# A change to a kernel

A Trainium2 kernel in raw Bass. Each change is traced through the code before it is run; then its result is given, and at the end why.

## The inputs

From the reference program:

~~~python
D_MODEL = 1024
BATCH = 1
SEQ = 512
DEPTH = 1
CHUNK = 64
N_META = 16
N_PAD = CHUNK - N_META
EPS = 1e-6
SSD_EXPAND = 2
SSD_D_INNER = SSD_EXPAND * D_MODEL
SSD_HEAD_DIM = 64
SSD_N_HEADS = SSD_D_INNER // SSD_HEAD_DIM
SSD_N_GROUPS = 8
SSD_HEADS_PER_GROUP = SSD_N_HEADS // SSD_N_GROUPS
SSD_D_STATE = 128
SSD_CONV_W = 4
SSD_CONV_DIM = SSD_D_INNER + 2 * SSD_N_GROUPS * SSD_D_STATE
SC_WIDTH = D_MODEL
SC_CONV_W = 3
N_BRANCH = 2
PEER_HEADS = 8
PEER_N_KEYS = 128
PEER_N_EXPERTS = PEER_N_KEYS * PEER_N_KEYS
PEER_D_KEY = 256
PEER_HALF = PEER_D_KEY // 2
PEER_TOPK = 16
PEER_BLOCK = CHUNK
PROJ_SIZES = (
    SSD_D_INNER,
    SSD_D_INNER,
    SSD_N_GROUPS * SSD_D_STATE,
    SSD_N_GROUPS * SSD_D_STATE,
    SSD_N_HEADS,
    SC_WIDTH,
    SC_WIDTH,
    SC_WIDTH,
    N_BRANCH * D_MODEL,
)
PROJ_TOTAL = sum(PROJ_SIZES)
MIX_WIDTH = D_MODEL
ATTN_WIDTH = MIX_WIDTH // 2
N_HEADS = 8
HEAD_DIM = ATTN_WIDTH // N_HEADS
POOL_WIDTH = MIX_WIDTH - ATTN_WIDTH
def setup_inputs(seed=0):
    out = dict(first_inputs(seed))
    for name, value in second_inputs(seed + 1).items():
        if name != "x":
            out[name + "_2"] = value
    return out
def setup_inputs(seed=0):
    import zlib
    import numpy as np
    out = dict(_drawn_inputs(seed))
    spreads = {}
    factors = {'ssd_conv_b': 3.663, 'ssd_d': 12.163, 'ssd_norm': 3.027, 'ln_ffn': 3.686}
    for name, (base, spread) in spreads.items():
        noise = np.random.default_rng([zlib.crc32(name.encode()), seed]).standard_normal(out[name].shape)
        drawn = base * np.exp(spread * noise) if base else spread * noise
        out[name] = __import__('jax').numpy.asarray(drawn.astype(out[name].dtype))
    for name, factor in factors.items():
        out[name] = (out[name] * factor).astype(out[name].dtype)
    return out
~~~

## The kernel

This version passes the check below. Parts that the changes do not touch are left out, as marked.

~~~python
from contextlib import ExitStack
import numpy as np
import concourse.bass as bass
from concourse import mybir
F32 = mybir.dt.float32
U32 = mybir.dt.uint32
ALU = mybir.AluOpType
ACT = mybir.ActivationFunctionType
AX = mybir.AxisListType
MUL, ADD, SUB = ALU.mult, ALU.add, ALU.subtract
T = 512
NT = 4
META = 16
L = META + T
WSLOT = 3072
G = 8
NEG = -3.0e38
class Queue:
    def __init__(self, sem, chain):
        self.sem, self.chain, self.n, self.items, self.seen = sem, chain, 0, [], {}
        self.cost = 0.0
        self.stream, self.tail, self.base = "main", {}, None
    def waits(self, after):
        need = {}
        def walk(x):
            if x is None:
                return
            if isinstance(x, tuple) and len(x) == 2 and isinstance(x[1], int):
                s, v = x
                if need.get(id(s), (s, 0))[1] < v:
                    need[id(s)] = (s, v)
            else:
                for y in x:
                    walk(y)
        walk(after)
        for k, (s, v) in need.items():
            if self.seen.get(k, 0) < v:
                self.seen[k] = v
                self.items.append(("wait", s, v))
    def __call__(self, fn, *after, mark=True):
        if self.chain:
            back = self.tail.get(self.stream, 0) if self.base is None else self.base
            if back:
                after = after + ((self.sem, back),)
        self.waits(after)
        if mark:
            self.n += 1
            self.tail[self.stream] = self.n
            self.items.append(("op", fn, self.sem, 1))
            return (self.sem, self.n)
        self.items.append(("op", fn, None, 0))
        return None
    def last(self):
        return (self.sem, self.tail.get(self.stream, 0) if self.chain else self.n)
    def apart(self, to=None):
        self.base = self.tail.get(self.stream, 0) if to is None else to
    def together(self):
        self.base = None
    def emit(self, eng):
        for it in self.items:
            if it[0] == "wait":
                eng.wait_ge(it[1], it[2])
            else:
                ins = it[1](eng)
                if it[2] is not None:
                    ins.then_inc(it[2], it[3])
class Lane:
    def __init__(self, sem):
        self.sem, self.n = sem, 0
    def start(self, queue, fn, *after):
        queue.waits((after, (self.sem, self.n) if self.n else None))
        self.n += 16
        queue.items.append(("op", fn, self.sem, 16))
        return (self.sem, self.n)
def b3(ap, n):
    return ap.unsqueeze(2).to_broadcast([ap.shape[0], ap.shape[1], n])
def bmid(ap, n):
    return ap.unsqueeze(1).to_broadcast([ap.shape[0], n, ap.shape[1]])
VEC = {}
# ... lines 80 to 84 left out
NVEC = _o
CON = {"ident": (0, 128), "ut": (128, 256), "sl": (256, 384), "neg": (384, 512), "ones": (512, 640),
       "iota": (640, 656), "rc": (656, 720)}
NCON = 720
NW = 3
NR = 8
ASPLIT = ((0, 2), (2, 4))
BSPLIT = ((0, 2), (2, 3), (3, 4))
EW = 1.3
VW = 1.5
SX = 1.6
def build(nc, A, out):
    ctx = ExitStack()
    with ctx:
        sem = lambda n: ctx.enter_context(nc.semaphore(n))
        sbx = lambda cx, n, s, d=F32: cx.enter_context(nc.sbuf_tensor(n, s, d))
        sb = lambda n, s, d=F32: sbx(ctx, n, s, d)
        V, S, P, Gp, D = (Queue(sem("s_dve"), True), Queue(sem("s_act"), True), Queue(sem("s_pe"), False),
                          Queue(sem("s_pool"), True), Queue(sem("s_sp"), False))
# ... lines 104 to 106 left out
        C = {k: con[:, a:b] for k, (a, b) in CON.items()}
        W = {k: vec[:, a:b] for k, (a, b) in VEC.items()}
# ... lines 109 to 119 left out
        junk = sb("junk", [128, 1024])
        eidx = sb("eidx", [128, NT, 128], U32)
        gate = sb("gate", [128, NT, 128])
        ring = [sb(f"ring{i}", [128, 1024]) for i in range(NR)]
        u2 = sb("u2", [128, 1024])
# ... lines 125 to 132 left out
        bank = [ctx.enter_context(nc.psum_tensor(f"ps{i}", [128, 512], F32)) for i in range(8)]
        bfree = [None] * 8
        wlane, wfree, wn = [lane(f"wl{i}") for i in range(NW)], [None] * NW, [0]
        rl, rf = [lane(f"rl{i}") for i in range(NR)], [None] * NR
        turn = {"lo": 0, "hi": 0}
        def take(which="lo"):
            i = turn[which] % 4 + (4 if which == "hi" else 0)
            turn[which] += 1
            return i, bfree[i]
        def fence():
            return [q.last() for q in (V, S, P) if q.n]
        def weights(src, n, *after):
            i = wn[0] % NW
            wn[0] += 1
            tok = wlane[i].start(D, lambda e: e.dma_start(wr[i][:, 0:n], src), wfree[i], after)
            return i, wr[i], tok
        def size(ap):
            n = 1
            for x in ap.shape[1:]:
                n *= x
            return n
        def mm(o, l, r, start, stop, *after, mark=False):
            P.cost += max(64, size(r)) / 600.0
            return P(lambda e: e.matmul(o, l, r, start=start, stop=stop, skip_group_check=True), *after, mark=mark)
        def tr(o, i, idn, *after, mark=False):
            P.cost += 0.12
            return P(lambda e: e.transpose(o, i, idn), *after, mark=mark)
        def vts(o, i, a, b, o0, o1=None, *after):
            V.cost += 0.07 + size(i) / 1500.0
            return V(lambda e: e.tensor_scalar(o, i, a, b, o0, **({} if o1 is None else {"op1": o1})), *after)
        def vtt(o, a, b, op, *after):
            V.cost += 0.07 + size(a) / 960.0
            return V(lambda e: e.tensor_tensor(o, a, b, op), *after)
        def stt(o, a, s, b, op0, op1, *after):
            V.cost += 0.07 + size(a) / 960.0
            return V(lambda e: e.scalar_tensor_tensor(out=o, in0=a, scalar=s, in1=b, op0=op0, op1=op1), *after)
        def act(o, i, f, *after, **kw):
            return S(lambda e: e.activation(o, i, f, **kw), *after)
        def copy(o, i, *after):
            V.cost += 0.07 + size(i) / 960.0
            return V(lambda e: e.tensor_copy(o, i), *after)
        def mset(o, v, *after):
            return V(lambda e: e.memset(o, v), *after)
        def recip(o, i, *after):
            return V(lambda e: e.reciprocal(o, i), *after)
        def red(o, i, op, *after):
            V.cost += 0.07 + size(i) / 960.0
            return V(lambda e: e.tensor_reduce(o, i, AX.X, op), *after)
        def top8(v8, i8, x, drop, *after):
            V.cost += (3 if drop else 2) * (0.1 + size(x) / 960.0)
            V(lambda e: e.max(v8, x), *after)
            r = V(lambda e: e.max_index(i8, v8, x))
            if drop:
                r = V(lambda e: e.match_replace(out=x, in_to_replace=v8, in_values=x, imm_value=NEG))
            return r
        def load(name, o, src, *after):
            return lane(name).start(D, lambda e: e.dma_start(o, src), *after)
        def store(ln, o, src, *after):
            return ln.start(S, lambda e: e.dma_start(o, src), *after)
        def rsqrt(o, ss, tmp, inv_n, *after):
            v, a = tmp
            t = vts(v, ss, inv_n, 1e-6, MUL, ADD, *after)
            t = act(a, v, ACT.Ln, t)
            t = act(a, a, ACT.Exp, scale=-0.5)
            vtt(o, a, a, MUL, t)
            vtt(o, o, v, MUL)
            vts(o, o, -0.5, 1.5, MUL, ADD)
            return vtt(o, o, a, MUL)
        def softplus(o, x, tmp, *after):
            e, w, l = tmp
            vts(l, x, -1.0, None, MUL, None, *after)
            t = vtt(l, l, x, ALU.min)
            t = act(e, l, ACT.Exp, t)
            t = vts(w, e, 1.0, None, ADD, None, t)
            t = act(l, w, ACT.Ln, t)
            vts(w, w, -1.0, None, ADD, None, t)
            vts(o, w, 0.0, None, ALU.is_equal)
            vtt(l, l, o, ADD)
            vtt(w, w, o, ADD)
            recip(w, w)
            vtt(l, l, w, MUL)
            vtt(l, l, e, MUL)
            vts(o, x, 0.0, None, ALU.max)
            return vtt(o, o, l, ADD)
        def merge(*streams):
            live = [[0.0, s, x] for s, x in streams if s is not None]
            while live:
                one = min(live, key=lambda x: x[0])
                p, v = P.cost, V.cost
                if next(one[1], None) is None:
                    live.remove(one)
                    continue
                one[0] += max(P.cost - p, V.cost - v) + one[2]
                yield True
        t_con = load("l_con", con[:], A["con"])
        t_vec = load("l_vec", vec[:], A["vec"])
        t_x = [load(f"l_x{t}", h2[:, t, :], A["x"][128 * t:128 * t + 128, :]) for t in range(2)]
        t_wdt = load("l_wdt", wdt[:], A["wdt"])
        got = {}
        def mixer(t0, t1):
# ... lines 233 to 236 left out
            chunks = ([(0, 16, None)] if m0 else []) + [(m0 + 128 * c, 128, c) for c in range(nt)]
            nc_ = len(chunks)
            f = fence()
            with ExitStack() as pa:
# ... lines 241 to 272 left out
                mset(sm[:], 1.0, f)
                for q, (src, w_, col, tk) in enumerate(srcs):
                    tt = act(junk[0:w_, :], src, ACT.Square, f, tk, V.last(), P.last() if P.n else None,
                             accum_out=sm[0:w_, q:q + 1])
                rsqrt(sm[:, 8:12], sm[:, 0:4], (sm[:, 16:20], sm[:, 24:28]), 1.0 / 1024, tt)
                for q, (src, w_, col, tk) in enumerate(srcs):
                    tk = vts(junk[0:w_, :], src, sm[0:w_, 8 + q:9 + q], None, MUL, None, P.last() if P.n else None)
                    for kk in (0, 4):
                        i, fr = take()
                        for k in range(kk, kk + 4):
                            m = tr(bank[i][:, (k - kk) * 128:(k - kk) * 128 + w_], junk[0:w_, k * 128:(k + 1) * 128],
                                   ident[0:w_, 0:w_], fr, tk, t_con, mark=(k == kk + 3))
                        S.apart()
                        for k in range(kk, kk + 4):
# ... lines 287 to 291 left out
                if m0:
                    ta = act(aneg[:], W["alog"], ACT.Exp, t_vec)
                    vts(aneg[:], aneg[:], -1.0, None, MUL, None, ta)
                mset(dt[:], 0.0)
                i, fr = take()
                for c, (col, w_, _) in enumerate(chunks):
                    for k in range(8):
                        m = mm(bank[i][0:w_, 32 * c:32 * c + 32], uT[:, k, col:col + w_], wdt[:, 32 * k:32 * k + 32],
                               k == 0, k == 7, tu, fr, t_wdt, mark=(k == 7))
                for c, (col, w_, _) in enumerate(chunks):
                    td = vtt(dt[0:w_, c, :], bank[i][0:w_, 32 * c:32 * c + 32], W["dtb"][0:w_, :], ADD, m)
                bfree[i] = td
                dflat, aflat = dt[:].rearrange("p c h -> p (c h)"), av[:].rearrange("p c h -> p (c h)")
                softplus(aflat, dflat, [x[:] for x in sp])
                copy(dflat, aflat)
                ta = vtt(av[:], dt[:], bmid(aneg[:], nc_), MUL)
                i, fr = take()
                for c, (col, w_, _) in enumerate(chunks):
                    mm(bank[i][0:w_, 32 * c:32 * c + 32], ut[0:w_, 0:w_], av[0:w_, c, :], c == 0, True, ta, fr)
                for c, (col, w_, _) in enumerate(chunks):
                    m = mm(bank[i][:, 256 + 32 * c:288 + 32 * c], ones[0:w_, :], av[0:w_, c, :], False, True, mark=True)
                mset(te[:], 0.0)
                for c, (col, w_, _) in enumerate(chunks):
                    copy(ac[0:w_, c, :], bank[i][0:w_, 32 * c:32 * c + 32], m)
                    t1 = vtt(te[0:w_, c, :], bank[i][0:w_, 256 + 32 * c:288 + 32 * c], ac[0:w_, c, :], SUB)
                for c, (col, w_, _) in enumerate(chunks):
                    act(ea[0:w_, c, :], ac[0:w_, c, :], ACT.Exp, t1)
                    act(te[0:w_, c, :], te[0:w_, c, :], ACT.Exp)
                    t_dec = act(et[:, c, :], bank[i][:, 256 + 32 * c:288 + 32 * c], ACT.Exp)
                bfree[i] = t_dec
                yield True
                f_y = fence()
                def conv_in(hst, width):
                    b = cnt[0] % 3
                    cnt[0] += 1
                    if m0:
                        tk = mset(xp[b][:, 0:width], 0.0, xpf[b])
                    else:
                        tk = copy(xp[b][:, 0:width], hst, xpf[b])
                    return b, xp[b], tk
                def short_units(j):
                    k_ = {}
                    def product(s_):
                        if s_ == 2:
                            k_["w"] = weights(A["wsc"][j], 3072)
                        wi, w, tw = k_["w"]
                        off = m0 if s_ == 0 else 0
                        i, fr = take()
                        for k in range(8):
                            m = mm(bank[i][:, 0:n - off], w[:, k * 384 + s_ * 128:k * 384 + s_ * 128 + 128],
                                   uT[:, k, off:n], k == 0, k == 7, fr, tw, tu, mark=(k == 7))
                        if s_ == 0:
                            wfree[wi] = m
                        k_[s_] = (i, m)
                    def keep_x():
                        i, m = k_[2]
                        bfree[i] = k_["x"] = act(xs_[:], bank[i][:, 0:n], ACT.Copy, m, got.get("xs_"), f)
                    def times():
                        i, m = k_[1]
                        b, x, _ = conv_in(hsc[:, j, :], 2)
                        bfree[i] = got["xs_"] = vtt(x[:, 2:2 + n], bank[i][:, 0:n], xs_[:], MUL, k_["x"], m)
                        copy(hsc[:, j, :], x[:, n:n + 2])
                        sw, cv = W["scw"], tmpy[:, 0:nr]
                        vts(cv, x[:, m0:m0 + nr], sw[:, 3 * j:3 * j + 1], None, MUL)
                        for k in (1, 2):
                            xpf[b] = stt(cv, x[:, m0 + k:m0 + k + nr], sw[:, 3 * j + k:3 * j + k + 1], cv, MUL, ADD)
                    def finish():
                        i, m = k_[0]
                        bfree[i] = vtt(scT[:, j, :], bank[i][:, 0:nr], tmpy[:, 0:nr], MUL, m)
# ... lines 361 to 367 left out
                    def product(s_):
                        if s_ in (0, 3):
                            k_["w"] = weights(A["wg"][g, s_ // 3], 3072)
                        wi, w, tw = k_["w"]
                        so = 128 * s_ if s_ < 3 else 0
                        i, fr = take()
                        for k in range(8):
                            m = mm(bank[i][:, 0:n], w[:, k * 384 + so:k * 384 + so + 128], uT[:, k, :], k == 0, k == 7,
                                   fr, tw, tu, mark=(k == 7))
                        if s_ == 2:
                            wfree[wi] = m
                        k_[s_] = (i, m)
# ... lines 380 to 394 left out
                    def smooth(s_):
                        k_["xc"] = act(xg[:, s_, :], xg[:, s_, :], ACT.Silu, k_[("v", s_)],
                                       bias=W["convb"][:, 4 * g + s_:4 * g + s_ + 1])
                    def z_product():
                        wi, w, tw = k_["w"]
                        i, fr = take()
                        for c in range(nt):
                            for k in range(8):
                                m = mm(bank[i][:, 256 * c:256 * c + 256], uT[:, k, m0 + 128 * c:m0 + 128 * c + 128],
                                       w[:, k * 384 + 128:k * 384 + 384], k == 0, k == 7, fr, tw, mark=(k == 7))
                        wfree[wi] = m
                        k_["z"] = (i, m)
                    def z_keep():
                        i, m = k_["z"]
                        bfree[i] = k_["tz"] = act(zs[g % 2][:].rearrange("p a b -> p (a b)"), bank[i][:, 0:256 * nt],
                                                  ACT.Silu, m, v_done[g % 2], f)
                        for j in range(2):
                            k_["td"] = act(dD[g % 2][:, j, :], ident, ACT.Copy, pe_done[g % 2], f,
                                           scale=W["dskip"][:, 2 * g + j:2 * g + j + 1])
                    def ready():
                        cur[g] = (k_["xc"], k_["tz"], k_["td"])
                    def unit(s_):
                        return (lambda: product(s_), lambda: convolve(s_), lambda: smooth(s_))
                    return [unit(s_) for s_ in range(4)] + [(z_product, z_keep, ready)]
                def pipeline(units):
                    for q in range(len(units) + 2):
                        for lag in range(3):
                            if 0 <= q - lag < len(units) and units[q - lag][lag] is not None:
                                units[q - lag][lag]()
                        yield True
                def scan(g):
                    xg, zg, dg = xc[g % 2], zs[g % 2], dD[g % 2]
                    t_xc, t_z, t_d = cur[g]
                    free = got.get("scan")
                    real = [(c, col, q) for c, (col, w_, q) in enumerate(chunks) if q is not None]
                    tms, ts_, tx, tb, txw = {}, {}, {}, {}, {}
                    def slopes(c, q):
                        S.apart()
                        for h in range(4):
                            ts_[q] = act(sla[q][:, h, :], sl, ACT.Copy, ta, free, f,
                                         scale=av[:, c, 4 * g + h:4 * g + h + 1])
                        S.together()
                    def turn_chunk(c, col, w_):
                        i, fr = take("hi")
                        for s_ in range(3):
                            m = tr(bank[i][0:w_, s_ * 128:s_ * 128 + 128], xg[:, s_, col:col + w_], ident, fr, t_xc,
                                   mark=(s_ == 2))
                        return i, m
                    def keep_chunk(c, w_, i, m):
                        S.apart()
                        tb[c] = act(btm[c][0:w_, :], bank[i][0:w_, 256:384], ACT.Copy, m, free, f)
                        for h in range(4):
                            bfree[i] = tx[c] = act(xdt[c][0:w_, 64 * h:64 * h + 64], bank[i][0:w_, 64 * h:64 * h + 64],
                                                   ACT.Copy, ta, scale=dt[0:w_, c, 4 * g + h:4 * g + h + 1])
                        S.together()
                        txw[c] = vtt(xw[c][0:w_, :].rearrange("p (h e) -> p h e", h=4),
                                     xdt[c][0:w_, :].rearrange("p (h e) -> p h e", h=4),
                                     b3(te[0:w_, c, 4 * g:4 * g + 4], 64), MUL, tx[c], t_dec)
                    for c, col, q in real:
                        slopes(c, q)
                    held = {}
                    for c, (col, w_, q) in enumerate(chunks):
                        held[c] = turn_chunk(c, col, w_)
                        yield True
                        if q is not None:
                            i, fr = take("hi")
                            for h in range(4):
# ... lines 462 to 465 left out
                        yield True
                        if q is not None:
                            i, m = held[("d", q)]
                            bfree[i] = tms[q] = act(mt[:, q].rearrange("p a b -> p (a b)"), bank[i][:], ACT.Exp, m,
                                                    free, f)
                    for c, col, q in real:
# ... lines 472 to 474 left out
                        bfree[i] = vtt(cbm[q][:], bank[i][:, 0:128], ut, MUL, m)
                        tms[q] = vtt(mt[:, q], mt[:, q], bmid(cbm[q][:], 4), MUL, tms[q])
                        if q == 0:
                            yield True
                    for c, (col, w_, q) in enumerate(chunks):
                        i2, fr = take("hi")
                        m2 = mm(bank[i2][:, 0:256], btm[c][0:w_, :], xw[c][0:w_, :], True, True, fr, txw[c], tb[c],
                                mark=True)
                        if q is not None:
                            yield True
                            i, fr = take("hi")
# ... lines 486 to 502 left out
                            S.together()
                            bfree[i2] = got[("st", g)] = vtt(st[:, g, :], st[:, g, :], bank[i2][:, 0:256], ADD, tst, m2)
                            bfree[i] = vtt(yc, yc, bank[i][:, 0:256], ADD, tyo)
                            ty = v_done[g % 2] = vtt(yc, yc, zg[:, q, :], MUL, t_z)
                            yield True
                            got["ss"] = act(junk[:, 0:256], yc, ACT.Square, ty, accum_out=ss[:, q, g:g + 1])
                        else:
                            bfree[i2] = got[("st", g)] = copy(st[:, g, :], bank[i2][:, 0:256], m2)
                    pe_done[g % 2] = m
                    got["scan"] = [m, got[("st", g)]]
                for step in range(G + 1):
                    lead = (group_units(step) if step < G else []) + (short_units(step - 1) if step else [])
                    yield from merge((pipeline(lead), 0.001), (scan(step - 1) if step else None, SX))
                pb.close()
                f2 = fence()
                ynT = sbx(pa, f"ynT_{t0}", [128, 16, nr])
                g1 = sbx(pa, f"g1_{t0}", [128, 2, nr])
                t_sc = V.last()
                rsqrt(rs[0][:], ss[:].rearrange("p c g -> p (c g)"), (rs[1][:], rs[2][:]), 1.0 / 256, got["ss"])
                for c in range(nt):
                    yv = yh[:, c, :].rearrange("p (g e) -> p g e", g=8)
                    t_y = vtt(yv, yv, b3(rs[0][:, 8 * c:8 * c + 8], 256), MUL)
                for j in range(16):
                    i, fr = take(("lo", "hi")[j % 2])
# ... lines 527 to 531 left out
                    yield True
                t_free = P.last()
                for j in range(8):
                    wi, w, tw = weights(A["wgate"][j], 2048)
                    wi2, w2, tw2 = weights(A["wso"][j], 3072)
                    ps = []
                    for q_, (kn, rhs, wv, tv, base) in enumerate((
                            (8, uT, w, tw, 0), (8, uT, w, tw, 1024), (16, ynT, w2, tw2, 0), (8, scT, w2, tw2, 2048))):
                        i, fr = take(("lo", "hi")[j % 2])
# ... lines 541 to 545 left out
                        if q_ == 1:
                            wfree[wi] = P.last()
                        ps.append((i, m))
                        yield True
                    wfree[wi2] = P.last()
                    for q_ in range(2):
                        i, m = ps[q_]
                        bfree[i] = tg = act(g1[:, q_, :], bank[i][:, 0:nr], ACT.Sigmoid, m, got.get("g1"), f2)
                    i, m = ps[2]
                    bfree[i] = vtt(g1[:, 0, :], g1[:, 0, :], bank[i][:, 0:nr], MUL, m, tg)
                    i, m = ps[3]
                    bfree[i] = vtt(g1[:, 1, :], g1[:, 1, :], bank[i][:, 0:nr], MUL, m)
                    got["g1"] = t_mg = vtt(mg[:, j, :], g1[:, 0, :], g1[:, 1, :], ADD, t_free)
                    yield True
                for hf in range(4):
                    wi, w, tw = weights(A["wo"][hf], 2048)
                    for t in range(nt):
                        i, fr = take()
                        for k in range(8):
                            m = mm(bank[i][:, 0:256], mg[:, k, 128 * t:128 * t + 128], w[:, 256 * k:256 * k + 256],
                                   k == 0, k == 7, fr, tw, t_mg, mark=(k == 7))
                        hv = h2[:, t0 + t, 256 * hf:256 * hf + 256]
                        bfree[i] = got["h2"] = vtt(hv, hv, bank[i][:, 0:256], ADD, m)
                        yield True
                    wfree[wi] = P.last()
        def turned(dst, gvec, t0, t1, rs_out, *after):
            for t in range(t0, t1):
                tt = act(junk[:], h2[:, t, :], ACT.Square, after, P.last(), V.last(), accum_out=sm[:, t:t + 1])
            nt = t1 - t0
            rsqrt(rs_out, sm[:, t0:t1], (sm[:, 16:16 + nt], sm[:, 24:24 + nt]), 1.0 / 1024, tt)
            for t in range(t0, t1):
                tk = vts(junk[:], h2[:, t, :], rs_out[:, t - t0:t - t0 + 1], None, MUL, None, P.last())
                for kk in (0, 4):
                    i, fr = take()
                    for k in range(kk, kk + 4):
                        m = tr(bank[i][:, (k - kk) * 128:(k - kk) * 128 + 128], junk[:, k * 128:(k + 1) * 128], ident,
                               fr, tk, mark=(k == kk + 3))
                    S.apart()
                    for k in range(kk, kk + 4):
                        tu = act(dst[:, k, 128 * (t - t0):128 * (t - t0) + 128],
                                 bank[i][:, (k - kk) * 128:(k - kk) * 128 + 128], ACT.Copy, m, scale=gvec[:, k:k + 1])
                    S.together()
                    bfree[i] = got["turned"] = tu
                yield True
        def choose(t0, t1):
            nt = t1 - t0
            nr = 128 * nt
            f = fence()
            with ExitStack() as pa:
                bb = lambda nm, s, d=F32: sbx(pa, f"{nm}_{t0}", s, d)
                u2T = bb("u2T", [128, 8, nr])
                q_sb = [bb(f"q_sb{i}", [128, nr]) for i in range(2)]
                s_sb = [bb(f"s_sb{i}", [128, nr]) for i in range(2)]
                sv = bb("sv", [128, nt, 16, 16])
                si = bb("si", [128, nt, 16, 16], U32)
                sif = bb("sif", [128, 16, 16])
                cand = bb("cand", [128, 8, 256])
                cv = bb("cv", [128, 8, 16])
                ci = bb("ci", [128, 8, 16], U32)
                cx = [bb(f"cx{i}", [128, 8, 16]) for i in range(3)]
                cu = bb("cu", [128, 8, 16], U32)
                rd = bb("rd", [128, 8])
                yield from turned(u2T, W["lnffn"], t0, t1, rs2[:, t0:t1], f)
                tu = got["turned"]
                for hj in range(16):
                    if hj % 2 == 0:
                        wi, w, tw = weights(A["wq"][hj // 2], 2304)
                    i, fr = take()
                    for k in range(8):
                        c0 = (hj % 2) * 1024 + k * 128
                        m = mm(bank[i][:, 0:nr], w[:, c0:c0 + 128], u2T[:, k, :], k == 0, k == 7, fr, tw, tu,
                               mark=(k == 7))
                    qq, s2 = q_sb[hj % 2], s_sb[hj % 2]
                    bfree[i] = tq = act(qq[:], bank[i][:, 0:nr], ACT.Copy, m, got.get(("qq", hj % 2)), f)
                    i, fr = take("hi")
                    for t in range(nt):
                        m = mm(bank[i][:, 128 * t:128 * t + 128], qq[:, 128 * t:128 * t + 128],
                               w[:, 2048 + 128 * (hj % 2):2176 + 128 * (hj % 2)], t == 0, True, fr, tq,
                               mark=(t == nt - 1))
                    got[("qq", hj % 2)] = m
                    if hj % 2 == 1:
                        wfree[wi] = P.last()
                    bfree[i] = tsb = act(s2[:], bank[i][:, 0:nr], ACT.Copy, m, got.get(("s_sb", hj % 2)), f)
                    for t in range(nt):
                        for r_ in range(2):
                            got[("s_sb", hj % 2)] = top8(sv[:, t, hj, 8 * r_:8 * r_ + 8], si[:, t, hj, 8 * r_:8 * r_ + 8],
                                                         s2[:, 128 * t:128 * t + 128], r_ == 0, tsb)
                        yield True
                for t in range(nt):
                    copy(sif[:], si[:, t])
                    s4 = sv[:, t].rearrange("p (h j) k -> p h j k", j=2)
                    i4 = sif[:].rearrange("p (h j) k -> p h j k", j=2)
                    for h in range(8):
                        cd = cand[:, h, :].rearrange("p (a b) -> p a b", a=16)
                        vtt(cd, b3(s4[:, h, 0, :], 16), bmid(s4[:, h, 1, :], 16), ADD)
                        for r_ in range(2):
                            top8(cv[:, h, 8 * r_:8 * r_ + 8], ci[:, h, 8 * r_:8 * r_ + 8], cand[:, h, :], r_ == 0)
                        yield True
                    red(rd[:], cv[:], ALU.max)
                    gt = gate[:, t0 + t, :].rearrange("p (h k) -> p h k", h=8)
                    tg = vtt(gt, cv[:], b3(rd[:], 16), SUB)
                    tg = act(gate[:, t0 + t, :], gate[:, t0 + t, :], ACT.Exp, tg)
                    vts(cu[:], ci[:], 4, None, ALU.logical_shift_right)
                    copy(cx[0][:], cu[:])
                    vts(cu[:], ci[:], 15, None, ALU.bitwise_and)
                    copy(cx[1][:], cu[:])
                    for half in range(2):
                        for h in range(8):
                            oh = cand[:, h, :].rearrange("p (a b) -> p a b", a=16)
                            vtt(oh, b3(cx[half][:, h, :], 16), bmid(C["iota"], 16), ALU.is_equal)
                            vtt(oh, oh, bmid(i4[:, h, half, :], 16), MUL)
                            if h % 4 == 3:
                                yield True
                        red(cx[half][:].rearrange("p h k -> p (h k)"),
                            cand[:].rearrange("p h (a b) -> p (h a) b", b=16), ADD)
                    stt(cx[2][:], cx[0][:], 128.0, cx[1][:], MUL, ADD)
                    got[("e", t0 + t)] = copy(eidx[:, t0 + t, :], cx[2][:].rearrange("p h k -> p (h k)"))
                    red(rd[:], gt, ADD, tg)
                    recip(rd[:], rd[:])
                    vtt(gt, gt, b3(rd[:], 16), MUL)
                    done.add(("chosen", t0 + t))
                    yield True
        def gather(n, t, which, k):
            s_ = n % NR
            src = A[which]
            return rl[s_].start(Gp, lambda e: e.indirect_dma_start(
                ring[s_][:], None, src, bass.IndirectOffsetOnAxis(ap=eidx[:, t, k:k + 1], axis=0)),
                got[("e", t)], rf[s_])
        def dot(j_, a, b, o, *after):
            V.cost += 1.1
            return V(lambda e: e.tensor_tensor_reduce(j_, a, b, 1.0, 0.0, MUL, ADD, o), *after)
        def experts():
            jobs = [(t, w, k) for t in range(NT) for w in ("pu", "pv") for k in range(128)]
            toks = []
            def ahead(n):
                while len(toks) < min(n + NR, len(jobs)) and ("chosen", jobs[len(toks)][0]) in done:
                    toks.append(gather(len(toks), *jobs[len(toks)]))
            for n, (t, which, k) in enumerate(jobs):
                if which == "pu" and k == 0:
                    yield ("chosen", t)
                    if n == 0:
                        ahead(0)
                    tu = stt(u2[:], h2[:, t, :], rs2[:, t:t + 1], rowa[:], MUL, MUL, t_rowa, got[("e", t)])
                    past = [tu[1], tu[1]]
                if len(toks) <= n:
                    ahead(n)
                s_ = n % NR
                if which == "pu":
                    V.apart(past[-2])
                    rf[s_] = dot((junke, acc)[k % 2][:], ring[s_][:], u2[:], dots[:, k:k + 1], toks[n])
                    V.together()
                elif k == 0:
                    ta = act(wgt[:], dots[:], ACT.Gelu, V.last())
                    vtt(wgt[:], wgt[:], gate[:, t, :], MUL, ta)
                    rf[s_] = vts(acc[:], ring[s_][:], wgt[:, 0:1], None, MUL, None, toks[n])
                    past = [rf[s_][1] - 1] * 2
                else:
                    V.apart(past[-2])
                    if k == 1:
                        rf[s_] = vts(junke[:], ring[s_][:], wgt[:, 1:2], None, MUL, None, toks[n])
                    else:
                        a_ = (acc, junke)[k % 2]
                        rf[s_] = stt(a_[:], ring[s_][:], wgt[:, k:k + 1], a_[:], MUL, ADD, toks[n])
                    V.together()
                past.append(rf[s_][1])
                nx = len(toks)
                if nx < len(jobs) and nx == n + NR and ("chosen", jobs[nx][0]) in done:
                    toks.append(gather(nx, *jobs[nx]))
                if which == "pv" and k == 127:
                    vtt(acc[:], acc[:], junke[:], ADD)
                    th = vtt(h2[:, t, :], h2[:, t, :], acc[:], ADD)
                    tt = act(acc[:], h2[:, t, :], ACT.Square, th, accum_out=se[:, 0:1])
                    rsqrt(se[:, 1:2], se[:, 0:1], (se[:, 2:3], se[:, 3:4]), 1.0 / 1024, tt)
# ... lines 719 to 721 left out
        def second(t0, t1, kv):
# ... lines 723 to 727 left out
            with ExitStack() as pa:
# ... lines 729 to 741 left out
                ao = ab("ao", [128, 512])
                yield from turned(hT, W["n1"], t0, t1, sm[:, 40:40 + nt], f)
                tu = got["turned"]
                for s3 in range(6):
                    wi, w, tw = weights(A["wqku"][s3], 2048)
                    for s_ in range(2):
# ... lines 748 to 753 left out
                        if s3 < 2:
                            bfree[i] = act(qT[:, j, :], bank[i][:, 0:nr], ACT.Copy, m, f, scale=0.125)
                            continue
                        if s3 < 4:
                            bfree[i] = t_qk = act(kT[:, j, q0:q0 + nr], bank[i][:, 0:nr], ACT.Copy, m, f)
                            continue
                        if t0 == 0:
                            mset(up[:, 0:16], 0.0, P.last(), f)
                        else:
                            copy(up[:, 0:16], uh[:, j, :], P.last(), f)
                        bfree[i] = copy(up[:, 16:16 + nr], bank[i][:, 0:nr], m)
                        copy(uh[:, j, :], up[:, nr:nr + 16])
                        prev, d = up, 1
                        for lv in range(j + 1):
                            o = wb[lv % 2]
                            vtt(o[:, 2 * d - 1:16 + nr], prev[:, 2 * d - 1:16 + nr], prev[:, d - 1:16 + nr - d], ADD)
                            prev = o
                            d *= 2
                        pl = wb[(j + 1) % 2]
                        h_ = 0
                        if t0 == 0:
                            vtt(pl[:, 16:32], prev[:, 16:32], C["rc"][:, 16 * j:16 * j + 16], MUL)
                            h_ = 16
                        vts(pl[:, 16 + h_:16 + nr], prev[:, 16 + h_:16 + nr], 1.0 / d, None, MUL)
                        tp = vtt(up[:, 16:16 + nr], pl[:, 16:16 + nr], up[:, 16:16 + nr], SUB)
                        i, fr = take("hi")
                        m = mm(bank[i][:, 0:nr], wpl[:, 128 * j:128 * j + 128], up[:, 16:16 + nr], True, True, fr,
# ... lines 781 to 783 left out
                        yield True
                    wfree[wi] = P.last()
                for hf in range(2):
                    wi, w, tw = weights(A["wv2"][hf], 2048)
                    for t in range(nt):
# ... lines 789 to 793 left out
                        yield True
                    wfree[wi] = P.last()
                i, fr = take()
                for t in range(nt):
# ... lines 798 to 800 left out
                x3 = xx[:].rearrange("p (t h) -> p t h", t=nt)
                vtt(x3, bank[i][:, 0:8 * nt].rearrange("p (t h) -> p t h", t=nt), bmid(W["bf"], nt), ADD, m)
                bfree[i] = vts(xx[:], xx[:], -1.0, None, MUL)
                t_lf = softplus(lf[:, t0:t1, :].rearrange("p t h -> p (t h)"), xx[:], [q_[:] for q_ in sp])
                i, fr = take()
                for t in range(t0, t1):
                    for jt in range(t + 1):
                        m = mm(bank[i][:, 8 * (t - t0):8 * (t - t0) + 8], ut if jt == t else ones, lf[:, jt, :],
                               jt == 0, jt == t, fr, t_lf, mark=(jt == t))
                bfree[i] = vts(cq[:].rearrange("p t h -> p (t h)"), bank[i][:, 0:8 * nt], -1.0, None, MUL, None, m)
                for h in range(8):
                    i, fr = take()
# ... lines 813 to 821 left out
                def front(t, h, b):
# ... lines 823 to 828 left out
                    m = mm(ps[:, kn - 128:kn], ident, neg, False, True, mark=True)
                    bfree[i] = vtt(lg[b][:, 0:kn], ps[:, 0:kn], cb[:, h, 0:kn], ADD, m, t_cb, held.get(("lg", b)))
                    red(mxx[:, b:b + 1], lg[b][:, 0:kn], ALU.max)
                    vtt(mxx[:, 2 + b:3 + b], mxx[:, b:b + 1], cq[:, t - t0, h:h + 1], ADD)
                    tb = vtt(mxx[:, 4 + b:5 + b], cq[:, t - t0, h:h + 1], mxx[:, 2 + b:3 + b], SUB)
                    held[("e", b)] = act(lg[b][:, 0:kn], lg[b][:, 0:kn], ACT.Exp, tb, bias=mxx[:, 4 + b:5 + b],
                                         accum_out=den[:, h:h + 1] if t % 2 == 0 else mxx[:, 8 + h:9 + h])
                def back(t, h, b):
# ... lines 837 to 884 left out
            with ExitStack() as pa:
# ... lines 886 to 932 left out
                yield True
                S.waits([got.get(("ob", b)) for b in range(2)])
                got["out"] = act(junk[:, 0:1], sm[:, 0:1], ACT.Copy, V.last(), P.last())
        done = set()
        def main():
            for t0, t1 in ASPLIT:
                yield from mixer(t0, t1)
                yield from choose(t0, t1)
            with ExitStack() as pk:
                bk = lambda nm, s: sbx(pk, nm, s)
                kv = (bk("kT", [128, 4, T]), bk("vt", [128, NT, 512]), bk("cb", [128, 8, T]), bk("lf", [128, NT, 8]),
                      bk("uh", [128, 4, 16]), [lane(f"ol{i}") for i in range(2)])
                for t0, t1 in BSPLIT:
                    yield ("h3", t1 - 1)
                    yield from second(t0, t1, kv)
# ... lines 948 to 953 left out
        while any(g is not None for g in gens):
# ... lines 955 to 968 left out
            else:
                clock[1] += EW
        S.waits([got.get(("ob", b)) for b in range(2)])
        block = ctx.enter_context(nc.Block())
        block.sync(lambda e: D.emit(e))
# ... lines 974 to 981 left out
    def tiles(m, cols, kt):
        return m[:, :, cols].transpose(1, 0, 2).reshape(128, -1)
    def rows(v):
        return np.broadcast_to(v.reshape(1, -1), (128, v.size))
    def fm(v, n):
        return v.reshape(n, 128).T
# ... lines 988 to 1045 left out
def kernel(**inputs):
    import concourse.bacc as bacc
    from concourse.bass_utils import run_bass_kernel_spmd
    nc = bacc.Bacc("TRN2", target_bir_lowering=False, num_devices=1)
    arrays = laid_out(inputs)
    A = {k: nc.dram_tensor("in_" + k, a.shape, F32, kind="ExternalInput").ap() for k, a in arrays.items()}
    out = nc.dram_tensor("out_0", (T, 1024), F32, kind="ExternalOutput").ap()
    build(nc, A, out)
    r = run_bass_kernel_spmd(nc, [{"in_" + k: a for k, a in arrays.items()}], core_ids=[0])
    return r.results[0]["out_0"].reshape(1, T, 1024)
~~~

## The check

Each version is built for the chip and then run in the instruction-level simulator with its race detector on. The run must end, and the outputs must be finite and agree with the reference within bounds. A version can fail by a data race, a semaphore race, a deadlock, NaN or inf, wrong values, a read of memory that it has not written, or a refusal by the build. The simulator fills memory that was never written with NaN and refuses most reads of bytes that still belong to an earlier tile.

## Change 1, to the kernel above

~~~diff
--- before.py
+++ after.py
@@ -178,13 +178,18 @@
         def red(o, i, op, *after):
             V.cost += 0.07 + size(i) / 960.0
             return V(lambda e: e.tensor_reduce(o, i, AX.X, op), *after)
-        def top8(v8, i8, x, drop, *after):
-            V.cost += (3 if drop else 2) * (0.1 + size(x) / 960.0)
-            V(lambda e: e.max(v8, x), *after)
-            r = V(lambda e: e.max_index(i8, v8, x))
-            if drop:
-                r = V(lambda e: e.match_replace(out=x, in_to_replace=v8, in_values=x, imm_value=NEG))
-            return r
+        def side_by_side(*parts):
+            start = V.tail.get(V.stream, 0)
+            home, live = V.stream, list(enumerate(parts))
+            for q, _ in live:
+                V.tail[q] = start
+            while live:
+                for q, p_ in list(live):
+                    V.stream = q
+                    if next(p_, None) is None:
+                        live.remove((q, p_))
+            V.stream = home
+            V.tail[home] = max(V.tail[q] for q in range(len(parts)))
         def load(name, o, src, *after):
             return lane(name).start(D, lambda e: e.dma_start(o, src), *after)
         def store(ln, o, src, *after):
@@ -598,13 +603,35 @@
                 s_sb = [bb(f"s_sb{i}", [128, nr]) for i in range(2)]
                 sv = bb("sv", [128, nt, 16, 16])
                 si = bb("si", [128, nt, 16, 16], U32)
-                sif = bb("sif", [128, 16, 16])
-                cand = bb("cand", [128, 8, 256])
-                cv = bb("cv", [128, 8, 16])
-                ci = bb("ci", [128, 8, 16], U32)
+                sif = bb("sif", [128, nt, 16, 16])
+                cand = bb("cand", [128, nt, 256])
+                cv = bb("cv", [128, nt, 8, 16])
+                ci = bb("ci", [128, nt, 8, 16], U32)
+                cu = [bb(f"cu{i}", [128, 8, 16], U32) for i in range(2)]
                 cx = [bb(f"cx{i}", [128, 8, 16]) for i in range(3)]
-                cu = bb("cu", [128, 8, 16], U32)
+                oh = [bb(f"oh{i}", [128, 8, 256]) for i in range(2)]
                 rd = bb("rd", [128, 8])
+                t_s = [None, None]
+                def top16(v16, i16, x, tk):
+                    for r_ in range(2):
+                        v8, i8 = v16[:, 8 * r_:8 * r_ + 8], i16[:, 8 * r_:8 * r_ + 8]
+                        V.cost += 0.1 + size(x) / 960.0
+                        V(lambda e: e.max(v8, x), tk)
+                        yield True
+                        V.cost += 0.1 + size(x) / 960.0
+                        V(lambda e: e.max_index(i8, v8, x))
+                        yield True
+                        if r_ == 0:
+                            V.cost += 0.1 + size(x) / 960.0
+                            V(lambda e: e.match_replace(out=x, in_to_replace=v8, in_values=x, imm_value=NEG))
+                            yield True
+                def pairs(t, h):
+                    copy(sif[:, t, 2 * h:2 * h + 2, :], si[:, t, 2 * h:2 * h + 2, :])
+                    yield True
+                    vtt(cand[:, t, :].rearrange("p (a b) -> p a b", a=16), b3(sv[:, t, 2 * h, :], 16),
+                        bmid(sv[:, t, 2 * h + 1, :], 16), ADD)
+                    yield True
+                    yield from top16(cv[:, t, h, :], ci[:, t, h, :], cand[:, t, :], None)
                 yield from turned(u2T, W["lnffn"], t0, t1, rs2[:, t0:t1], f)
                 tu = got["turned"]
                 for hj in range(16):
@@ -626,43 +653,56 @@
                     if hj % 2 == 1:
                         wfree[wi] = P.last()
                     bfree[i] = tsb = act(s2[:], bank[i][:, 0:nr], ACT.Copy, m, got.get(("s_sb", hj % 2)), f)
-                    for t in range(nt):
-                        for r_ in range(2):
-                            got[("s_sb", hj % 2)] = top8(sv[:, t, hj, 8 * r_:8 * r_ + 8], si[:, t, hj, 8 * r_:8 * r_ + 8],
-                                                         s2[:, 128 * t:128 * t + 128], r_ == 0, tsb)
-                        yield True
+                    t_s[hj % 2] = tsb
+                    yield True
+                    if hj % 2 == 0:
+                        continue
+                    h = hj // 2
+                    side_by_side(*[top16(sv[:, t, hj - 1 + j, :], si[:, t, hj - 1 + j, :],
+                                         s_sb[j][:, 128 * t:128 * t + 128], t_s[j])
+                                   for t in range(nt) for j in range(2)])
+                    got[("s_sb", 0)] = got[("s_sb", 1)] = V.last()
+                    yield True
+                    side_by_side(*[pairs(t, h) for t in range(nt)])
+                    yield True
                 for t in range(nt):
-                    copy(sif[:], si[:, t])
-                    s4 = sv[:, t].rearrange("p (h j) k -> p h j k", j=2)
-                    i4 = sif[:].rearrange("p (h j) k -> p h j k", j=2)
-                    for h in range(8):
-                        cd = cand[:, h, :].rearrange("p (a b) -> p a b", a=16)
-                        vtt(cd, b3(s4[:, h, 0, :], 16), bmid(s4[:, h, 1, :], 16), ADD)
-                        for r_ in range(2):
-                            top8(cv[:, h, 8 * r_:8 * r_ + 8], ci[:, h, 8 * r_:8 * r_ + 8], cand[:, h, :], r_ == 0)
-                        yield True
-                    red(rd[:], cv[:], ALU.max)
-                    gt = gate[:, t0 + t, :].rearrange("p (h k) -> p h k", h=8)
-                    tg = vtt(gt, cv[:], b3(rd[:], 16), SUB)
-                    tg = act(gate[:, t0 + t, :], gate[:, t0 + t, :], ACT.Exp, tg)
-                    vts(cu[:], ci[:], 4, None, ALU.logical_shift_right)
-                    copy(cx[0][:], cu[:])
-                    vts(cu[:], ci[:], 15, None, ALU.bitwise_and)
-                    copy(cx[1][:], cu[:])
-                    for half in range(2):
-                        for h in range(8):
-                            oh = cand[:, h, :].rearrange("p (a b) -> p a b", a=16)
-                            vtt(oh, b3(cx[half][:, h, :], 16), bmid(C["iota"], 16), ALU.is_equal)
-                            vtt(oh, oh, bmid(i4[:, h, half, :], 16), MUL)
-                            if h % 4 == 3:
+                    i4 = sif[:, t].rearrange("p (h j) k -> p h j k", j=2)
+                    def soft():
+                        gt = gate[:, t0 + t, :].rearrange("p (h k) -> p h k", h=8)
+                        red(rd[:], cv[:, t], ALU.max)
+                        yield True
+                        tg = vtt(gt, cv[:, t], b3(rd[:], 16), SUB)
+                        tg = act(gate[:, t0 + t, :], gate[:, t0 + t, :], ACT.Exp, tg)
+                        yield True
+                        for _ in range(4):
+                            yield True
+                        red(rd[:], gt, ADD, tg)
+                        yield True
+                        recip(rd[:], rd[:])
+                        yield True
+                        vtt(gt, gt, b3(rd[:], 16), MUL)
+                    def index(half):
+                        if half == 0:
+                            vts(cu[0][:], ci[:, t], 4, None, ALU.logical_shift_right)
+                        else:
+                            vts(cu[1][:], ci[:, t], 15, None, ALU.bitwise_and)
+                        yield True
+                        copy(cx[half][:], cu[half][:])
+                        yield True
+                        for hh in (0, 4):
+                            o4 = oh[half][:, hh:hh + 4, :].rearrange("p h (a b) -> p (h a) b", b=16)
+                            vtt(o4, b3(cx[half][:, hh:hh + 4, :].rearrange("p h k -> p (h k)"), 16),
+                                bmid(C["iota"], 64), ALU.is_equal)
+                            yield True
+                            for h in range(hh, hh + 4):
+                                q4 = oh[half][:, h, :].rearrange("p (a b) -> p a b", b=16)
+                                vtt(q4, q4, bmid(i4[:, h, half, :], 16), MUL)
                                 yield True
                         red(cx[half][:].rearrange("p h k -> p (h k)"),
-                            cand[:].rearrange("p h (a b) -> p (h a) b", b=16), ADD)
+                            oh[half][:].rearrange("p h (a b) -> p (h a) b", b=16), ADD)
+                    side_by_side(index(0), index(1), soft())
                     stt(cx[2][:], cx[0][:], 128.0, cx[1][:], MUL, ADD)
                     got[("e", t0 + t)] = copy(eidx[:, t0 + t, :], cx[2][:].rearrange("p h k -> p (h k)"))
-                    red(rd[:], gt, ADD, tg)
-                    recip(rd[:], rd[:])
-                    vtt(gt, gt, b3(rd[:], 16), MUL)
                     done.add(("chosen", t0 + t))
                     yield True
         def gather(n, t, which, k):
~~~

### Trace

1. The diff, in order.
   - Helpers: `top8` goes. `side_by_side` comes in; it touches `V.stream` and `V.tail` only.
   - `choose` buffers: `sif`, `cv`, `ci` gain an `nt` dimension. `cand` becomes `[128, nt, 256]`, `cu` becomes a pair, `oh` is new (two of `[128, 8, 256]`).
   - New generators `top16` and `pairs`; they write `sv`, `si`, `s_sb`, `sif`, `cand`, `cv`, `ci`.
   - The `hj` loop: top-16 work moves to odd `hj`, four streams for `nt = 2`, then `pairs` streams.
   - The last loop: `soft`, `index(0)`, `index(1)` run as three streams and write `gate`, `rd`, `cu`, `cx`, `oh`.

2. Does `side_by_side` keep each stream chained? Take `start = 100` and four parts. `V.tail[0..3] = 100`. The first round queues ops 101, 102, 103, 104, each with back 100. In the second round part 0 queues op 105 with back 101, and so on. `Queue.__call__` adds `((self.sem, back),)` because `V.base` is None, so every op waits for its own predecessor. At the end `V.tail[home]` is the maximum of the tails, which is the last op queued. The Trainium skill describes VectorE as a strict FIFO, so the count at that value covers the streams' earlier ops. A later home op is therefore ordered behind all parts.

3. Do the parts share bytes? In the top-16 phase part (t, j) uses `sv[:, t, hj-1+j]`, `si` likewise, and `s_sb[j]` columns 128t to 128t+128. For `hj = 1` that is rows 0 and 1 of each t, all disjoint. `pairs(t, h)` uses `cand[:, t]` and `cv[:, t, h]`, disjoint by t. In the last phase `index(half)` owns `cu[half]`, `cx[half]`, `oh[half]`. `soft` owns `rd` and `gate[:, t0+t]`, and reads `cv`. No overlap.

4. Is the refill of `s_sb` ordered? For `hj = 2` the copy into `s_sb[0]` waits on `got[("s_sb", 0)]`, set to `V.last()` after the home tail became the maximum. On an even `hj`, `continue` skips the V work, and `t_s[0]` holds that `act` token until the odd trip passes it as `tk`. The weights slot is still released by `wfree[wi] = P.last()` before the `continue`. Ordered for trips 0, 1, 2 and 15.

5. Is the gate handled across engines? `vtt(gt, ...)` yields token tg, `act(... Exp, tg)` waits on it, and `red(rd[:], gt, ADD, tg)` waits on the act's token. The first `red` of `rd` precedes it in the same stream. `copy(eidx...)` and `done` come after the three streams have joined, so `experts` cannot be released before the gate is normalised. Closed.

6. Are the new operands legal in shape? `o4` is `[128, 64, 16]` for four heads. `b3` of `[128, 64]` gives `[128, 64, 16]`, and `bmid(C["iota"], 64)` gives the same. `q4` is `[128, 16, 16]` against `bmid` of a 16-wide row. The final reduce yields `[128, 128]`. All are VectorE in SBUF, and these counts agree.

7. Space. With `nt = 2`: `oh` adds 16384 bytes, `cand` drops 6144, `sif` adds 1024, `cv`, `ci`, `cu` add 512 each. Growth is 12800 bytes per partition. The listed `choose` buffers sum to 8192 + 2048·6 + 1024·3 + 1536 + 16384 + 32 = 41504 bytes. The `mixer` scope is left before `choose` opens its own; in it `ynT` (16384), `g1` (2048) and the eight-block `uT` (8704) are printed, while `yh`, `scT`, `mg` are used with sizes implying 16384, 8192 and 8192. Without `mg` that is already 51712, so `choose` stays under that peak.

8. Who writes `sv[..., 0:8]`? `Queue.__call__` does not call the function: it does `self.items.append(("op", fn, self.sem, 1))`, and `emit` later runs `ins = it[1](eng)` inside the block, after all generators have ended. Every captured variable is thus looked up at emission. In the old `top8`, `v8`, `i8` were parameters, one binding per call. In `top16` they are assigned in a loop of one generator frame: `v8, i8 = v16[:, 8 * r_:8 * r_ + 8], ...`, and the lambdas `e.max(v8, x)`, `e.max_index(i8, v8, x)` and `e.match_replace(... in_to_replace=v8 ...)` sit in that loop. Is the value frozen anywhere, for example by a default argument or a helper call? No: they are passed directly to `V`, unlike `vtt` or `copy`, whose arguments are bound per call.

9. Emission by hand for t = 0, hj = 0. The frame ends with r_ = 1, so `v8 = sv[:, 0, 0, 8:16]` and `i8 = si[:, 0, 0, 8:16]`. The five instructions become max into 8:16, max_index into 8:16, match_replace using 8:16, max into 8:16 again, max_index into 8:16 again. `x` and `tk` do not change, so they are right. Elements 0:8 of `sv` and `si` receive no write at all. The same holds for every (t, hj), and for `cv` and `ci` through `pairs`.

10. Who reads 0:8 first? After the first odd trip, `pairs(0, 0)` issues `copy(sif[:, t, 2 * h:2 * h + 2, :], si[:, t, 2 * h:2 * h + 2, :])`, all 16 entries of rows 0 and 1. Half of each row was never written under `si`. `si` is allocated afresh in `choose` after the `mixer` scope closed, and nothing else printed writes it. The next op adds `sv[:, t, 2 * h, :]`, again with 0:8 unwritten. The waits are intact, so this is not an ordering fault.

11. Ranking. The stream bookkeeping, sharing and space checks close. The unwritten halves of `si` and `sv` are certain on every schedule and met in the first `choose`, before any output could carry NaN or wrong numbers. The expected first failure is the read of unwritten or formerly owned bytes at the `sif` copy.

Verdict before the run: it reads memory that it has not written, or goes out of bounds (chance of passing: 3 in 100).

### Result

The version read memory that it had not written, or went out of bounds.

~~~text
RuntimeError: Attempt to read data for sbuf tensor si_0 (id: 91) accessed memory that's potentially conflicting with
  - scT_0 (line 100, 
~~~

## Trying a fix

Steps 8 to 10 found this: `si_0` (id 91) is step 10's unwritten `si` half, on bytes that still belong to `scT_0` (line 100; the message is cut there). Each `top16` lambda must keep its own trip's `v8` and `i8`; other printed queueing helpers bind per call.

~~~diff
--- before.py
+++ after.py
@@ -617,12 +617,12 @@
                         v8, i8 = v16[:, 8 * r_:8 * r_ + 8], i16[:, 8 * r_:8 * r_ + 8]
                         V.cost += 0.1 + size(x) / 960.0
-                        V(lambda e: e.max(v8, x), tk)
+                        V(lambda e, v8=v8: e.max(v8, x), tk)
                         yield True
                         V.cost += 0.1 + size(x) / 960.0
-                        V(lambda e: e.max_index(i8, v8, x))
+                        V(lambda e, v8=v8, i8=i8: e.max_index(i8, v8, x))
                         yield True
                         if r_ == 0:
                             V.cost += 0.1 + size(x) / 960.0
-                            V(lambda e: e.match_replace(out=x, in_to_replace=v8, in_values=x, imm_value=NEG))
+                            V(lambda e, v8=v8: e.match_replace(out=x, in_to_replace=v8, in_values=x, imm_value=NEG))
                             yield True
                 def pairs(t, h):
~~~

Defaults freeze the slices when each instruction is queued, and `emit` passes only the engine, so both halves of `sv`, `si`, `cv` and `ci` are written before they are read. Counts, waits and space stay as they were. The remaining risk is a hidden fault in the streams: integer keys in `V.tail` would clash if the left-out driver lines also used 0 or 1 as stream names. The printed joins look sound, so passing is likely. Chance of passing: 87 in 100.

The patched version passed the check.

The pass confirms that the per-trip slices cure the fault: both halves of the rows are now written, and the streams and their joins stay as the change made them, so nothing is given up and no order is added. The clash over stream names that the forecast left open did not show. The four defaults, on three lambdas, ran together, so none is proven alone, and the patched version was not run on a chip.

## Why change 1 failed

The deciding rule is Python's, applied to the printed `Queue`: a name captured by a queued lambda is looked up when `emit` calls it, not when it is queued. Before the change, `top8` took `v8` and `i8` as parameters, so each call had its own binding. A chip would be harmed as well (not run): by the code, stale `si` and `sv` entries feed `cand`, `cv` and `eidx`, and `eidx` selects the rows gathered.

The trace in hindsight. Steps 8 to 10 decided it and hold. The message names `si_0` but not the reading instruction; in `choose`, which is printed whole, only the copy into `sif` reads `si`.

Step 7 is false where it says the "eight-block `uT` (8704) are printed": only `ynT` and `g1` have printed allocations, and that of `uT` lies in left-out lines, as do those of `yh` and `scT`. Its peak of 51712 bytes is therefore partly inferred. Its sums 41504 and 12800 recount correctly.

The patched version's pass, in the simulator, bears out the checks of stream chaining, `s_sb` reuse, gate order and space, since it keeps those lines.

To carry over. When a lambda is queued to be called later, check each captured name against the moment of emission: if the name is assigned again in the same frame, in a loop or otherwise, every lambda that captured it sees the last value. Passing the value as a parameter or a default binds it when the lambda is queued.
